# A change to a kernel

A Trainium2 kernel in raw Bass. Each change is traced through the code before it is run; then its result is given, and at the end why.

## The inputs

From the reference program:

~~~python
D_MODEL = 1024
BATCH = 1
SEQ = 256
DEPTH = 1
HEAD_DIM = 64
N_FOX_HEADS = 8
N_DSA_HEADS = 8
N_IDX_HEADS = 4
IDX_DIM = 64
TOPK_MAX = 256
Q_BLOCK = 128
N_BUCKETS = 32
MAX_DISTANCE = 128
D_FF = 4 * D_MODEL
EPS = 1e-6
FOX_W = N_FOX_HEADS * HEAD_DIM
DSA_W = N_DSA_HEADS * HEAD_DIM
SPLIT_SIZES = [
    FOX_W, FOX_W, FOX_W,
    N_FOX_HEADS,
    DSA_W, DSA_W, DSA_W,
    N_IDX_HEADS * IDX_DIM,
    IDX_DIM,
    N_IDX_HEADS,
    D_MODEL, D_MODEL,
]
D_IN = int(sum(SPLIT_SIZES))
SPLIT_POINTS = [int(v) for v in np.cumsum(SPLIT_SIZES)[:-1]]
DEPTH_2 = 2
CHUNK = 64
MEM_LEN = 256
N_A_LAYERS = DEPTH_2 // 2
N_B_LAYERS = DEPTH_2 - N_A_LAYERS
MEM_HEADS = 4
MEM_HEAD_DIM = 64
MEM_W = MEM_HEADS * MEM_HEAD_DIM
MAIN_W = D_MODEL - MEM_W
CONV_W = MAIN_W
CONV_K = 3
DIFF_HEAD_DIM = 64
DIFF_HEADS = MAIN_W // (2 * DIFF_HEAD_DIM)
DIFF_QK = DIFF_HEADS * DIFF_HEAD_DIM
ROPE_DIM = DIFF_HEAD_DIM // 4
ROPE_THETA = 500000.0
D_FF_2 = 4 * D_MODEL
SUBLN_EPS = 1e-5
def setup_inputs(seed=0):
    out = dict(first_inputs(seed))
    for name, value in second_inputs(seed + 1).items():
        if name != "x":
            out[name + "_2"] = value
    return out
def setup_inputs(seed=0):
    import zlib
    import numpy as np
    out = dict(_drawn_inputs(seed))
    spreads = {}
    factors = {'g_norm1': 3.106,
     'b_forget': 4.674,
     'g_norm2': 2.995,
     'norm_mlp_2': 4.221,
     'b_q_norm_2': 8.0,
     'b_lam_2': 3.909,
     'b_subln_2': 8.0,
     'kv_norm_2': 6.675,
     'k_norm_2': 8.0,
     'mem_norm_2': 8.0,
     'mem_q_norm_2': 8.0,
     'mem_k_norm_2': 8.0}
    for name, (base, spread) in spreads.items():
        noise = np.random.default_rng([zlib.crc32(name.encode()), seed]).standard_normal(out[name].shape)
        drawn = base * np.exp(spread * noise) if base else spread * noise
        out[name] = __import__('jax').numpy.asarray(drawn.astype(out[name].dtype))
    for name, factor in factors.items():
        out[name] = (out[name] * factor).astype(out[name].dtype)
    return out
~~~

## The kernel

This version passes the check below. Parts that the changes do not touch are left out, as marked.

~~~python
from contextlib import ExitStack
import numpy as np
import concourse.bass as bass
from concourse import mybir
F32 = mybir.dt.float32
F32R = mybir.dt.float32r
ALU = mybir.AluOpType
ACT = mybir.ActivationFunctionType
AX = mybir.AxisListType
P = 128
T = 256
TT = T // P
D = 1024
KT = D // P
HD = 64
HEADS = 8
# ... lines 17 to 24 left out
EPS = 1e-6
# ... lines 26 to 29 left out
C_QF, C_KF, C_VF, C_F = 0, 512, 1024, 1536
C_QD, C_KD, C_VD = 1544, 2056, 2568
C_QI, C_KI, C_WI = 3080, 3336, 3400
# ... lines 33 to 39 stand in the diff
MLP_LOOPS = 3
BODY = 8
ADA_UNITS = 24
ADA_FIRST = 8
# ... lines 44 to 53 left out
def plan_units(w):
    units = []
    def n_unit(name, src, col, user, pieces=None):
# ... lines 57 to 59 left out
    def k_unit(name, src, row, col, user=None):
        rows = src[row:row + 512, col:col + 512].rearrange("(k p) n -> p k n", p=P)
# ... lines 62 to 108 left out
    mlp("mlp2", w["w_up"][1], w["w_down"][1])
    return units
# ... lines 111 to 117 stand in the diff
        + [f"{what}{h - (what == 'oT')}" for h in range(1, DIFF_HEADS) for what in ("pv", "oT")] + ["oT5", "sum7"])
# ... lines 119 to 125 stand in the diff
G_FOX, G_DSA, G_M0, G_M1 = 0, 4, 8, 10
class Count:
# ... lines 128 to 141 left out
def host_tables():
    t = np.arange(P)
    ident = np.eye(P, dtype=np.float32)
# ... lines 145 to 150 left out
    half = 8
# ... lines 152 to 164 left out
    large = 16 + (np.log(np.maximum(n, 1).astype(np.float32) / np.float32(16)) / np.float32(np.log(8.0))
                  * np.float32(16)).astype(np.int32)
    bucket = np.where(n < 16, n, np.minimum(large, 31))
    buckets = np.zeros((33, 384), np.float32)
# ... lines 169 to 175 stand in the diff
    slot_of, value_of, slot_count = {}, {}, [0] * RING
    for i, (kind, n) in enumerate(loads):
        slot_count[i % RING] += 16 * (len(units[n][2]) if kind == "w" else 1)
        slot_of[kind, n], value_of[kind, n] = i % RING, slot_count[i % RING]
    assert all(slot_of["w", n] == n % RING for n in range(N_MLP0, N_UNITS))
    lin_bank, before, evac_value = [], [], []
    emptied, order = {"a": 0, "v": 0}, []
# ... lines 183 to 189 left out
    misc_no = {name: i for i, name in enumerate(MISC)}
    power_no = {name: i for i, name in enumerate(POWERS)}
    spread_no = {name: i for i, name in enumerate(SPREAD)}
# ... lines 193 to 199 left out
    with ctx:
        def sb(name, shape, dt=F32):
            return ctx.enter_context(nc.sbuf_tensor(name, shape, dt))
        def sem(name):
            return ctx.enter_context(nc.semaphore(name))
# ... lines 205 to 207 left out
        xT = sb("xT", [P, KT, T])
        h_hi = sb("h_hi", [P, KT, T], F32R)
        h_lo = sb("h_lo", [P, KT, T], F32R)
        u_hi = sb("u_hi", [P, KT, T], F32R)
        u_lo = sb("u_lo", [P, KT, T], F32R)
        fresh = sb("fresh", [P, 2, 512])
        qk = sb("qk", [P, 8, T])
        v_tok = sb("v_tok", [P, TT, 512])
        big = sb("big", [P, 16, T])
        head_bias = sb("head_bias", [P, HEADS, 384])
        idx = sb("idx", [P, 384])
        probs = sb("probs", [P, 2, 512])
        probsT = sb("probsT", [P, 2, 512])
        y_tok = sb("y_tok", [P, TT, 512])
# ... lines 222 to 228 stand in the diff
        ada_late = sb("ada_late", [P, 2, T])
        stat = sb("stat", [P, 96])
        top8 = sb("top8", [P, 2, 8])
        minus_half = sb("minus_half", [P, 1])
        rel = sb("rel", [P, 8])
        def flat(t, a, b):
# ... lines 235 to 245 stand in the diff
        lam_in = big[:, 9, :].rearrange("p (a d) -> p a d", a=4)
        diff_v = flat(big, 0, 6).rearrange("p (t n) -> p t n", t=TT)
        diff_q = big[:, 10:16, :]
        chunk_mask = head_bias[:, 4, :]
# ... lines 250 to 275 stand in the diff
        f_in, f_exp, f_ln, f_ready, sel_ready, f_bc, f_copied, fox_bias = (sem(s) for s in (
            "f_in", "f_exp", "f_ln", "f_ready", "sel_ready", "f_bc", "f_copied", "fox_bias"))
        idx_mm, idx_relu, idx_added, picked, dsa_bias = (sem(s) for s in (
            "idx_mm", "idx_relu", "idx_added", "picked", "dsa_bias"))
        score_mm, score_max, exp_done, turned, turned_copied, y_turned, y_copied = (sem(s) for s in (
            "score_mm", "score_max", "exp_done", "turned", "turned_copied", "y_turned", "y_copied"))
        branch_done, half_done = sem("branch_done"), sem("half_done")
# ... lines 283 to 289 stand in the diff
        block = ctx.enter_context(nc.Block())
        @block.sync
        def _(sp):
# ... lines 293 to 298 left out
            def slot_free(kind, n):
# ... lines 300 to 302 left out
                kind, m = loads[i]
                if kind == "w":
                    sp.wait_ge(lo_w, m + 1)
                elif m < ADA_FIRST:
                    sp.wait_ge(ada_used, m + 1)
                else:
                    sp.wait_ge(ada_part_sum, m - ADA_FIRST + 1)
            def load_unit(n):
                slot_free("w", n)
                for at, src in units[n][2]:
                    sp.dma_start(slot_view(n, at, src.shape[-1]), src).then_inc(raw_full[slot_of["w", n]], 16)
            def load_ada(a):
# ... lines 315 to 317 left out
                sp.dma_start(w_raw[:, s, :].rearrange("p (k n) -> p k n", k=KT), cols).then_inc(raw_full[s], 16)
# ... lines 319 to 321 left out
            def load_mlp(n0, up, down):
# ... lines 323 to 326 left out
                with sp.Fori(0, MLP_LOOPS) as turn:
                    for k in range(BODY):
# ... lines 329 to 333 left out
                        sp.wait_ge(lo_w, free)
# ... lines 335 to 337 left out
                        else:
                            c0 = 512 * (k % 2)
                            sp.dma_start(w_raw[:, n % RING, :].rearrange("p (j k n) -> p j k n", j=1, k=4),
                                         down_rows[:, bass.ds(at, 1), :, c0:c0 + 512]).then_inc(raw_full[n % RING], 16)
# ... lines 342 to 350 stand in the diff
            sp.dma_start(buckets[0:33, :], tables["buckets"]).then_inc(small_in, 16)
            load(("a", 3), ("w", 15))
            sp.wait_ge(misc_read, misc_no["row"] + 1)
            sp.dma_start(bass.AP(bias_dram.tensor, bias_dram.offset, [[P * SKEW, HEADS], [SKEW, P], [1, 384]]),
                         bias_row[0:HEADS, :].unsqueeze(1).to_broadcast([HEADS, P, 384])).then_inc(bias_out, 16)
            sp.wait_ge(bias_out, 16)
            sp.wait_ge(ada_ready, 1)
# ... lines 358 to 364 left out
            sp.dma_start(flat(big, 6, 9)[:, 0:2 * T + P], tables["rope"]).then_inc(late_in, 16)
            sp.dma_start(big[:, 9, :], vectors["b_lam"].partition_broadcast(P)).then_inc(late_in, 16)
            sp.dma_start(chunk_mask, tables["chunks"]).then_inc(late_in, 16)
# ... lines 368 to 377 stand in the diff
            def mm(dst, lhsT, rhs, start, stop):
                return pe.matmul(dst, lhsT, rhs, start=start, stop=stop, skip_group_check=True)
            def into_misc(name):
                if misc_no[name]:
                    pe.wait_ge(misc_read, misc_no[name])
            def start_unit(n, turn):
                pe.wait_ge(lo_w, n + 1 if turn is None else turn * BODY + (n + 1))
                if before[n]:
                    user, value = before[n]
                    pe.wait_ge(evac_a if user == "a" else evac_v, value if turn is None else turn * 4 + value)
            def product(n, hi, lo, first_tile=0, banks=None, start=True, turn=None, bank_order=False, job=None,
# ... lines 389 to 402 left out
                for at, (kt, nt, i) in enumerate(steps):
                    if job is not None and kt % 2 == 0 and nt == 0 and i != 2:
                        pair = (kt - tiles_first) % kts // 2
                        pe.wait_ge(fresh_lo if i == 1 else fresh_hi, job + pair + 1)
# ... lines 407 to 425 left out
            def ada_row_unit(a):
                slot = slot_of["a", a]
                tiles = w_raw[:, slot, :].rearrange("p (k n) -> p k n", k=KT)
                pe.wait_ge(raw_full[slot], value_of["a", a])
                if a % 2 == 0 and a:
                    pe.wait_ge(ada_copied, a // 2)
                for kt in range(KT):
                    last = mm(ps_ada[0:1, (a % 2) * T:(a % 2) * T + T], vec[:, V_C + kt:V_C + kt + 1], tiles[:, kt, :],
                              kt == 0 and a % 2 == 0, kt == KT - 1)
                last.then_inc(ada_used, 1)
            def ada_columns(a):
# ... lines 437 to 439 left out
                last.then_inc(ada_done, 1)
            def ada_unit(a):
                pe.wait_ge(ada_part_sum, a - ADA_FIRST + 1)
                if a == ADA_FIRST:
                    pe.wait_ge(ada_ready, 1)
                for nt in range(2):
                    last = mm(ps_ada[:, 2 * a + nt:2 * a + nt + 1], ada_late[:, a % 2, nt * P:nt * P + P], ones[:, 0:1],
                              True, True)
                last.then_inc(ada_done, 1)
# ... lines 449 to 455 stand in the diff
                                  q == 0 and i == 0 and tt == 0, q == 3 and i == 1)
                last.then_inc(misc_full if q == 3 else sq_used, 1)
            def spread_sum(s, bank):
                name = f"sum{s}"
                pe.wait_ge(root_ready, power_no[name] + 1)
                if bank is ps_ada:
                    pe.wait_ge(spread_read, spread_no[name])
                for tt in range(TT):
                    at = root_at[name] + tt
                    last = mm(bank[:, tt * P:tt * P + P], root[:, at:at + 1].to_broadcast([P, P]), ident, True, True)
                last.then_inc(spread_full, 1)
            def qk_squares(name, n):
                into_misc("qk." + name)
                pe.wait_ge(evac_a, evac_value[n])
# ... lines 470 to 473 left out
                last.then_inc(misc_full, 1)
            def spread_qk(name, bank):
                name = "qk." + name
                pe.wait_ge(root_ready, power_no[name] + 1)
                if bank is ps_ada:
                    pe.wait_ge(spread_read, spread_no[name])
# ... lines 480 to 490 left out
            def to_T(dst_banks, src, sem_done, wait_q=None):
                for q, dst in enumerate(dst_banks):
                    if wait_q:
                        wait_q(q)
                    for i in range(2):
                        for tt in range(TT):
                            c0 = (2 * q + i) * P
                            last = pe.transpose(dst[:, i * T + tt * P:i * T + tt * P + P], src[:, tt, c0:c0 + P], ident)
                    last.then_inc(sem_done, 1)
# ... lines 500 to 506 left out
            def attention(name, n_pairs, q_tile, k_tile, values, blocks, span, filler):
                scores(q_tile(0), k_tile(0), span)
                for g in range(n_pairs):
                    filler(g)
                    G = pairs.up() - 1
# ... lines 512 to 522 left out
                    for odd in range(2):
                        pe.wait_ge(turned_copied, 2 * G + odd + 1)
                        for tt in range(TT):
                            mine = [(s, c0) for t, s, c0 in blocks if t == tt]
                            for i, (s, c0) in enumerate(mine):
                                at = (2 * odd + tt) * HD
                                last = mm(ps_misc[:, at:at + HD], probsT[:, odd, c0:c0 + P], values(2 * g + odd, s),
# ... lines 530 to 558 stand in the diff
                ada_columns(a)
            product_tok(3, u_hi, u_lo)
            qk_squares("mem1", 2)
            for n in range(N_IDX, N_GF):
# ... lines 563 to 571 left out
                if n == 5:
                    into_misc("wi")
                    pe.wait_ge(evac_a, evac_value[4])
                    for tt in range(TT):
                        last = pe.transpose(ps_misc[:, tt * P:tt * P + P], f_raw[:, tt * P:tt * P + P], ident)
# ... lines 577 to 583 stand in the diff
                            last = mm(acc[h][:, c0:c1], qi[base:base + HD, h // 2, tt * P:tt * P + P],
                                      ki[base:base + HD, 0:c1 - c0], True, True)
# ... lines 586 to 594 left out
                if n == 9:
                    into_misc("row")
                    pe.wait_ge(small_in, 48)
                    mm(ps_misc[0:HEADS, 0:384], rel[0:33, :], buckets[0:33, :], True, True).then_inc(misc_full, 1)
# ... lines 599 to 603 left out
            pe.wait_ge(evac_a, evac_value[11])
# ... lines 605 to 608 left out
            pe.wait_ge(misc_read, misc_no["fox3"] + 1)
# ... lines 610 to 731 left out
            pe.wait_ge(fresh_ready, J_YM1 + 1)
            pe.wait_ge(evac_a, evac_value[N_V + 2])
            d_scores(0)
            for h in range(DIFF_HEADS):
# ... lines 736 to 752 left out
                last.then_inc(misc_full, 1)
# ... lines 754 to 756 left out
            for i in range(4):
                product(N_O1 + i, u_hi, u_lo, job=J_YM1 if i == 0 else None, tiles_first=6)
                if i >= 1:
# ... lines 760 to 776 stand in the diff
                ins.then_inc(chain_a, 1)
                act.wait_ge(chain_a, 1)
# ... lines 779 to 785 left out
            def split_w(n, turn=None):
                if n >= N_UNITS:
                    return
                at = lambda value, per: value if turn is None else turn * per + value
                slot = slot_of["w", n]
                act.wait_ge(raw_full[slot], at(value_of["w", n], 32))
                if n >= RING:
                    act.wait_ge(unit_done, at(n - RING + 1, BODY))
                act.activation(w_hi[:, n % RING, :], w_raw[:, slot, :], ACT.Copy).then_inc(hi_w, 1)
                if n in ada_after:
                    scale_ada(ada_after[n])
            def split_h(job, hi, tile, turn=None, free=None):
                at = lambda value, per: value if turn is None else turn * per + value
                act.wait_ge(fresh_ready, at(job + 1, 4))
                if free:
                    act.wait_ge(unit_done, at(free, BODY))
                act.activation(flat(hi, tile, tile + 2), fresh[:, job % 2, :], ACT.Copy).then_inc(fresh_hi, 1)
            def evac(n, dst, func=ACT.Copy, scale=1.0):
                act.wait_ge(unit_done, n + 1)
                act.activation(dst, lin[lin_bank[n]][:, :], func, scale=scale).then_inc(evac_a, 1)
            def evac_qk(name, n, dst):
# ... lines 807 to 809 left out
                if i >= 2:
                    act.wait_ge(misc_full, misc_no[QK_NORMS[i - 2]] + 1)
# ... lines 812 to 819 stand in the diff
                for q in range(4):
                    act.wait_ge(xt_ready, 4 * (s - 2) + q + 1)
                    square_pair(s, q, flat(xT, 2 * q, 2 * q + 2))
            def exps(G, span, from_bank=False):
                for odd in range(2):
# ... lines 825 to 828 left out
                    for tt, (c0, c1) in enumerate(span):
                        at = 2 * odd + tt
                        last = act.activation(probs[:, odd, c0:c1], (acc[odd] if from_bank else probs[:, odd, :])[:, c0:c1],
                                              ACT.Exp, bias=stat[:, S_NMAX + at:S_NMAX + at + 1],
                                              accum_out=stat[:, S_SUM + 4 * (G % 2) + at:S_SUM + 4 * (G % 2) + at + 1])
                    last.then_inc(exp_done, 1)
            def copy_turned(name, g, G, width):
                before_me = misc_no[f"{name}{g}"]
                for odd in range(2):
                    h = 2 * G + odd
                    act.wait_ge(turned, h + 1)
                    if g >= 1:
                        act.wait_ge(misc_full, before_me)
# ... lines 842 to 866 stand in the diff
            split_w(0)
# ... lines 868 to 889 stand in the diff
            split_w(5)
            evac(3, flat(mem_v[:, 1], 0, 2))
# ... lines 892 to 898 stand in the diff
            evac(5, v_tok[:, 0, :], scale=HD ** -0.5)
            act.wait_ge(f_in, 1)
            link(act.activation(f_low[64:64 + HEADS, :], f_low[64:64 + HEADS, :], ACT.Exp))
            act.activation(f_low[64:64 + HEADS, :], f_low[64:64 + HEADS, :], ACT.Ln, bias=1.0).then_inc(f_ln, 1)
            split_w(9)
            evac(6, flat(qk, 0, 2), scale=HD ** -0.5)
            act.wait_ge(misc_full, misc_no["qk.mem1"] + 1)
            for h in range(IDX_HEADS):
# ... lines 907 to 909 left out
                act.activation(probs[:, h % 2, 0:384], acc[h][:, 0:384], ACT.Relu).then_inc(idx_relu, 1)
# ... lines 911 to 914 left out
            for q in range(4):
                act.wait_ge(f_bc, 4)
                act.activation(head_bias[:, 2 * q:2 * q + 2, 128:384], acc[q][:, :].rearrange("p (h s) -> p h s", h=2),
                               ACT.Copy, scale=-1.0).then_inc(f_copied, 1)
            split_w(12)
            evac(9, flat(qk, 6, 8))
            for n in (10, 11):
# ... lines 922 to 924 left out
                act.activation(v_tok[:, :, c0:c0 + 256], lin[lin_bank[n]][:, :].rearrange("p (t c) -> p t c", t=TT),
                               ACT.Copy).then_inc(evac_a, 1)
# ... lines 927 to 967 left out
            def mlp(n0, job_u, ahead=AHEAD):
                def up_step(n, step, turn=None, first=0):
                    at = lambda value, per: value if turn is None else turn * per + value
                    job = job_u + 2 * step
# ... lines 972 to 1050 left out
            def d_exps(h):
                act.wait_ge(d_max, h + 1)
                for m in range(2):
                    p = head_bias[:, 2 * (h % 2) + m, :]
                    for tt, (c0, c1) in enumerate(CAUSAL_SPAN):
                        at = 4 * (h % 2) + 2 * m + tt
                        last = act.activation(p[:, c0:c1], p[:, c0:c1], ACT.Exp, bias=stat[:, S_DNMAX + at:S_DNMAX + at + 1],
                                              accum_out=stat[:, S_DSUM + at:S_DSUM + at + 1])
# ... lines 1059 to 1061 left out
            for h in range(DIFF_HEADS):
                act.wait_ge(d_turned, h + 1)
                if h >= 2:
                    act.wait_ge(misc_full, misc_no[f"pv{h - 2}"] + 1)
                act.activation(probsT[:, h % 2, 0:384], ps_ada[:, 0:384], ACT.Copy).then_inc(d_copied, 1)
# ... lines 1067 to 1077 left out
            for i in range(4):
                if i < 3:
                    split_w(N_O1 + i + AHEAD)
                act.wait_ge(xt_ready, 20 + i + 1)
                square_pair(7, i, flat(xT, 2 * i, 2 * i + 2))
# ... lines 1083 to 1093 stand in the diff
                pool.wait_ge(fresh_hi, job + 1 if turn is None else turn * 4 + (job + 1))
                pool.tensor_tensor(flat(lo, tile, tile + 2), fresh[:, job % 2, :], flat(hi, tile, tile + 2).bitcast(F32),
                                   ALU.subtract).then_inc(fresh_lo, 1)
            def power(name):
                pool.wait_ge(misc_read, misc_no[name] + 1)
                at, width = root_at[name], 2 if name.startswith("sum") else 8
                pool.tensor_tensor(root[:, at:at + width], root[:, at:at + width],
                                   minus_half[:, 0:1].to_broadcast([P, width]), ALU.pow).then_inc(root_ready, 1)
# ... lines 1102 to 1110 left out
            def link(ins):
                ins.then_inc(chain_g, 1)
                pool.wait_ge(chain_g, chain.up())
            def ada_unit(a):
                tiles = w_raw[:, slot_of["a", a], :].rearrange("p (k n) -> p k n", k=KT)
                pool.wait_ge(ada_scaled, a - ADA_FIRST + 1)
                for half in (4, 2):
                    link(pool.tensor_tensor(tiles[:, 0:half, :], tiles[:, 0:half, :], tiles[:, half:2 * half, :], ALU.add))
                if a >= ADA_FIRST + 2:
                    pool.wait_ge(ada_done, a - 1)
# ... lines 1121 to 1138 stand in the diff
            for a in range(ADA_FIRST, 14):
                ada_unit(a)
# ... lines 1141 to 1143 left out
            pool.tensor_tensor(head_bias[:, :, 2 * P:3 * P], head_bias[:, :, 2 * P:3 * P], mask, ALU.add).then_inc(fox_bias, 1)
# ... lines 1145 to 1150 left out
            pool.wait_ge(score_max, HEADS)
            pool.tensor_tensor(head_bias[:, :, 0:P], toeplitz[:, :, P:2 * P], idx[:, 0:P].unsqueeze(1).to_broadcast([P, HEADS, P]),
                               ALU.add)
            pool.tensor_tensor(head_bias[:, :, P:3 * P], toeplitz, idx[:, P:3 * P].unsqueeze(1).to_broadcast([P, HEADS, 2 * P]),
                               ALU.add).then_inc(dsa_bias, 1)
# ... lines 1156 to 1211 left out
        def _(dve):
            chain = Count()
            def link(ins):
                ins.then_inc(chain_v, 1)
                dve.wait_ge(chain_v, chain.up())
            def split_w(n, turn=None):
                if n >= N_UNITS:
                    return
                dve.wait_ge(hi_w, n + 1 if turn is None else turn * BODY + (n + 1))
                dve.tensor_tensor(w_lo[:, n % RING, :], w_raw[:, slot_of["w", n], :], w_hi[:, n % RING, :].bitcast(F32),
                                  ALU.subtract).then_inc(lo_w, 1)
            def from_misc(name):
                dve.wait_ge(misc_full, misc_no[name] + 1)
            def mean_square(name, eps=EPS):
                from_misc(name)
                width, count = (2, D) if name.startswith("sum") else (8, HD)
                dve.tensor_scalar(root[:, root_at[name]:root_at[name] + width], ps_misc[:, 0:width], 1.0 / count, eps,
                                  ALU.mult, ALU.add).then_inc(misc_read, 1)
            def fresh_slot(job):
# ... lines 1231 to 1242 stand in the diff
                        for i in range(2):
                            k = 2 * q + i
                            last = dve.tensor_scalar(dst[:, i * T:i * T + T], dst[:, i * T:i * T + T], shift[:, k:k + 1], None,
                                                     ALU.add)
                    last.then_inc(fresh_ready, 1)
            def rstd_read():
                dve.drain().then_inc(spread_read, 1)
            def qk_scale(name, dst, gain, bank):
                dve.wait_ge(spread_full, spread_no["qk." + name] + 1)
# ... lines 1252 to 1254 left out
            def rope_add(name, dst):
# ... lines 1256 to 1258 left out
                last.then_inc(misc_read, 1)
                dve.wait_ge(misc_read, misc_no["rope." + name] + 1)
                i = rope_no["rope." + name]
                dve.wait_ge(rope_cos, i + 1)
                dve.tensor_tensor(dst, rope_sin, rope_cosines[:, i % 2, :], ALU.add).then_inc(rope_done, 1)
# ... lines 1264 to 1281 left out
            def attended(name, g, G, y_free=None):
# ... lines 1283 to 1286 left out
                for odd in range(2):
                    for tt in range(TT):
                        at, c0 = 2 * odd + tt, (2 * g + odd) * HD
                        last = dve.tensor_scalar(y_tok[:, tt, c0:c0 + HD], ps_misc[:, at * HD:at * HD + HD],
                                                 stat[:, S_INV + at:S_INV + at + 1], None, ALU.mult)
                last.then_inc(misc_read, 1)
# ... lines 1293 to 1325 stand in the diff
            dve.wait_ge(ada_ready, 1)
# ... lines 1327 to 1333 stand in the diff
            split_w(5)
            split_w(6)
# ... lines 1336 to 1339 left out
            dve.wait_ge(evac_a, evac_value[4])
            dve.wait_ge(small_in, 48)
# ... lines 1342 to 1349 left out
            last.then_inc(misc_read, 1)
            dve.wait_ge(f_ln, 1)
            link(dve.scalar_tensor_tensor(out=z, in0=z, scalar=0.0, in1=low, op0=ALU.min, op1=ALU.subtract))
            dve.tensor_tensor_scan(f_cum[64:64 + HEADS, :], ones[64:64 + HEADS, 0:1].to_broadcast([HEADS, T]), z, 0.0,
                                   ALU.mult, ALU.add).then_inc(f_ready, 1)
            dve.wait_ge(f_ready, 1)
            split_w(9)
            for h in range(IDX_HEADS):
# ... lines 1358 to 1360 left out
                for tt, (c0, c1) in enumerate(CAUSAL_SPAN):
                    wi = stat[:, S_WI + 4 * tt + h:S_WI + 4 * tt + h + 1]
# ... lines 1363 to 1533 left out
            for i in range(3):
# ... lines 1535 to 1537 left out
                dst = fresh_slot(J_CONV + i)
# ... lines 1539 to 1652 left out
            def o_take(h):
                job = J_DIFF + h // 2
                from_misc(f"oT{h}")
                dst = fresh_slot(job)[:, (h % 2) * T:(h % 2) * T + T]
                dve.tensor_scalar(dst, ps_misc[:, 0:T], vec[:, V_SUBLN:V_SUBLN + 1], None, ALU.mult).then_inc(misc_read, 1)
                if h % 2:
                    dve.drain().then_inc(fresh_ready, 1)
# ... lines 1660 to 1678 left out
            dve.wait_ge(spread_full, spread_no["sum7"] + 1)
            normed(J_H7, vec[:, V_MLP + 8:V_MLP + 16], ps_ada)
            rstd_read()
            mlp(N_MLP2, J_MLP2, ahead=AHEAD - 1)
# ... lines 1683 to 1693 stand in the diff
    from concourse import mybir as _mybir
    from concourse.bass_utils import run_bass_kernel_spmd as _run
    nc = _bacc.Bacc("TRN2", target_bir_lowering=False, num_devices=1)
    arrays = {}
    def give(name, a):
# ... lines 1699 to 1710 stand in the diff
~~~

## The check

Each version is built for the chip and then run in the instruction-level simulator with its race detector on. The run must end, and the outputs must be finite and agree with the reference within bounds. A version can fail by a data race, a semaphore race, a deadlock, NaN or inf, wrong values, a read of memory that it has not written, or a refusal by the build. The simulator fills memory that was never written with NaN and refuses most reads of bytes that still belong to an earlier tile.

## Change 1, to the kernel above

~~~diff
--- before.py
+++ after.py
@@ -33,7 +33,7 @@
 C_GF, C_GD = 3404, 4428
 V_C, V_ADA, V_G1, V_G2, V_GF, V_MIX, V_MLP, V_KV, V_MEM = 0, 8, 56, 64, 72, 80, 96, 112, 120
 V_CONV, V_SUBLN, V_BQ, V_K, V_MQ, V_MK = 128, 146, 147, 148, 149, 151
-VEC_ROWS2 = 25
+V_COLUMNS = 153
 RING = 4
 AHEAD = 3
 FF_STEPS = FF // 512
@@ -111,7 +111,7 @@
 N_MEM, N_IDX, N_FOX, N_GF, N_DSA, N_GD, N_BR, N_OUT, N_MLP0 = 0, 4, 6, 12, 16, 22, 26, 30, 34
 N_QM0, N_CONV, N_O0, N_MLP1, N_K, N_Q, N_V, N_O1, N_MLP2 = 66, 67, 76, 80, 112, 115, 119, 122, 126
 N_UNITS = 158
-MISC = (["vec", "qk.mem0", "sum1", "qk.mem1", "wi", "row"] + [f"fox{g}" for g in range(4)]
+MISC = (["sum0", "sum1", "qk.mem0", "qk.mem1", "wi", "row"] + [f"fox{g}" for g in range(4)]
         + [f"dsa{g}" for g in range(4)] + ["sum2", "sum3", "sum4", "qk.qm0", "mem0.0", "mem0.1", "sum5", "sum6",
            "qk.k0", "qk.k1", "qk.k2", "rope.k0", "qk.qm1", "rope.k1", "qk.q0", "rope.k2", "qk.q1", "qk.q2", "rope.q0",
            "rope.q1", "mem1.0", "rope.q2", "mem1.1", "pv0"]
@@ -119,7 +119,7 @@
 POWERS = [m for m in MISC if m[:3] in ("sum", "qk.")]
 QK_NORMS = [m for m in MISC if m.startswith("qk.")]
 ROPES = [m for m in MISC if m.startswith("rope.")]
-SPREAD = ["sum1", "qk.mem0", "qk.mem1"] + [m for m in POWERS if m not in ("sum1", "qk.mem0", "qk.mem1")]
+SPREAD = POWERS
 J_MEM, J_H1, J_FOX, J_DSA, J_MERGED, J_H2, J_MLP0 = 0, 4, 8, 10, 12, 16, 20
 J_H4, J_YM0, J_CONV, J_H5, J_MLP1 = 36, 40, 41, 44, 48
 J_KV, J_MIX1, J_YM1, J_DIFF, J_H7, J_MLP2 = 64, 68, 72, 73, 76, 80
@@ -169,7 +169,7 @@
     buckets[bucket, np.arange(384)] = dist >= 0
     buckets[32] = np.where(dist >= 0, 0, MASKED)
     return {"consts": consts, "chunks": chunks, "rope": rope, "buckets": buckets}
-def two_blocks(nc, x, w, vectors, tables, out):
+def two_blocks(nc, x, mem, w, vectors, tables, out):
     units = plan_units(w)
     assert len(units) == N_UNITS
     loads = plan_loads()
@@ -222,7 +222,7 @@
         mem_k = sb("mem_k", [P, 2, 2, T])
         mem_v = sb("mem_v", [P, 2, TT, MEM_W])
         consts = sb("consts", [P, 4 * P])
-        vec = sb("vec", [P, 2 * P])
+        vec = sb("vec", [P, V_COLUMNS])
         ada = sb("ada", [P, 48])
         gs = sb("gs", [P, 2, KT])
         root = sb("root", [P, root_columns])
@@ -235,11 +235,9 @@
             return t[:, a:b, :].rearrange("p a n -> p (a n)")
         ident, ones, heads2, causal = (consts[:, i * P:i * P + P] for i in range(4))
         ada_row = flat(big, 0, 8)[0:1, :]
-        mem_tok = flat(qk, 0, 8).rearrange("p (t n) -> p t n", t=TT)
-        x_tok = flat(head_bias, 0, HEADS)[:, 0:TT * D].rearrange("p (t n) -> p t n", t=TT)
-        out_tok = x_tok
+        memT = qk
         qi, ki = v_tok[:, 0, :].rearrange("p (a n) -> p a n", a=2), v_tok[:, 1, 0:T]
-        f_cum, rows, f_raw, f_low = y_tok[:, 0, 0:T], y_tok[:, 0, T:2 * T], y_tok[:, 1, 0:T], y_tok[:, 1, T:2 * T]
+        f_cum, f_raw, f_low = y_tok[:, 0, 0:T], y_tok[:, 1, 0:T], y_tok[:, 1, T:2 * T]
         buckets, bias_row = probsT[:, 0, 0:384], probsT[:, 1, 0:384]
         toeplitz = big[:, 8:16, :]
         cosT, sinT, perm = big[:, 6, :], big[:, 7, :], big[:, 8, 0:P]
@@ -250,26 +248,24 @@
         rope_sin = flat(head_bias, 0, 2)[:, 0:2 * T]
         rope_cosines = flat(head_bias, 5, 8)[:, 0:4 * T].rearrange("p (a n) -> p a n", a=2)
         head_ones = heads2.rearrange("p (h d) -> p h d", d=HD)[:, :, 0]
-        S_MEM, S_WI, S_MAX, S_NMAX, S_SUM, S_INV, S_DOT, S_LAM, S_NLAM = 0, 8, 16, 20, 24, 32, 36, 38, 40
+        S_WI, S_MAX, S_NMAX, S_SUM, S_INV, S_DOT, S_LAM, S_NLAM = 8, 16, 20, 24, 32, 36, 38, 40
         S_DMAX, S_DNMAX, S_DSUM, S_DINV, S_OSS, S_ORSTD = 44, 52, 60, 68, 76, 80
         bank = [ctx.enter_context(nc.psum_tensor(f"bank{i}", [P, 512], F32)) for i in range(8)]
         lin, acc, ps_ada, ps_misc = bank[0:2], bank[2:6], bank[6], bank[7]
         SKEW = 384 + 1
         bias_dram = nc.dram_tensor("bias_rows", (HEADS, P * SKEW), F32, kind="Internal").ap()
         raw_full = [sem(f"raw_full{s}") for s in range(RING)]
-        consts_in, rows_in, mem_in, x_in, small_in = (sem(s) for s in (
-            "consts_in", "rows_in", "mem_in", "x_in", "small_in"))
+        consts_in, vec_in, x_in, small_in = (sem(s) for s in ("consts_in", "vec_in", "x_in", "small_in"))
+        mem_in = [sem(f"mem_in{i}") for i in range(2)]
         bias_out, bias_in, late_in, y_out = (sem(s) for s in ("bias_out", "bias_in", "late_in", "y_out"))
         hi_w, lo_w, unit_done, evac_a, evac_v = (sem(s) for s in ("hi_w", "lo_w", "unit_done", "evac_a", "evac_v"))
         fresh_ready, fresh_hi, fresh_lo = sem("fresh_ready"), sem("fresh_hi"), sem("fresh_lo")
         chain_v, chain_a, chain_g = sem("chain_v"), sem("chain_a"), sem("chain_g")
         misc_full, misc_read = sem("misc_full"), sem("misc_read")
-        filled, vec_ready = sem("filled"), sem("vec_ready")
-        mem_sq, mem_var, mem_rstd, mem_scaled, mem_turned = (sem(s) for s in (
-            "mem_sq", "mem_var", "mem_rstd", "mem_scaled", "mem_turned"))
+        vec_ready = sem("vec_ready")
         ada_used, ada_copied, ada_scaled, ada_part_sum = (sem(s) for s in (
             "ada_used", "ada_copied", "ada_scaled", "ada_part_sum"))
-        ada_done, ada_ready, x_turned = sem("ada_done"), sem("ada_ready"), sem("x_turned")
+        ada_done, ada_ready = sem("ada_done"), sem("ada_ready")
         xt_ready, sq_ready, sq_used, root_ready, spread_full, spread_read = (sem(s) for s in (
             "xt_ready", "sq_ready", "sq_used", "root_ready", "spread_full", "spread_read"))
         qk_normed, rope_cos, rope_done = (sem(s) for s in ("qk_normed", "rope_cos", "rope_done"))
@@ -283,7 +279,6 @@
         lam_dots, lam_exp = sem("lam_dots"), sem("lam_exp")
         d_score, d_max, d_exp, mixed, d_turned, d_copied, o_copied, o_sq, o_var, o_rstd, o_scaled = (sem(s) for s in (
             "d_score", "d_max", "d_exp", "mixed", "d_turned", "d_copied", "o_copied", "o_sq", "o_var", "o_rstd", "o_scaled"))
-        out_turned, out_copied = sem("out_turned"), sem("out_copied")
         CAUSAL_BLOCKS, CAUSAL_SPAN = [(0, 0, 0), (1, 0, 128), (1, 1, 256)], [(0, 128), (128, 384)]
         FULL_BLOCKS, FULL_SPAN = [(0, 0, 0), (0, 1, 128), (1, 0, 256), (1, 1, 384)], [(0, 256), (256, 512)]
         ada_after = {loads[i - 1][1]: a for i, (kind, a) in enumerate(loads) if kind == "a" and a >= ADA_FIRST}
@@ -342,9 +337,11 @@
                 for n in range(n0 + 30, n0 + 32):
                     load_unit(n)
             sp.dma_start(consts[:, :], tables["consts"]).then_inc(consts_in, 16)
-            sp.dma_start(mem_tok, vectors["mem"].rearrange("(t p) d -> p t d", p=P)).then_inc(mem_in, 16)
+            for half in range(2):
+                sp.dma_start(memT[:, 4 * half:4 * half + 4, :], mem[:, 4 * half:4 * half + 4, :]).then_inc(mem_in[half], 16)
+            sp.dma_start(vec[:, :], tables["vec"]).then_inc(vec_in, 16)
             load(("w", 0), ("a", 0))
-            sp.dma_start(x_tok, x.rearrange("(t p) d -> p t d", p=P)).then_inc(x_in, 16)
+            sp.dma_start(xT[:, :, :], x).then_inc(x_in, 16)
             load(("w", 1), ("w", 2))
             sp.dma_start(rel[0:32, :], vectors["rel_bias"].rearrange("(b h) -> b h", h=HEADS)).then_inc(small_in, 16)
             sp.dma_start(rel[64:64 + HEADS, 0:1], vectors["b_forget"].rearrange("(h o) -> h o", o=1)).then_inc(small_in, 16)
@@ -368,10 +365,10 @@
             for n in range(N_K, N_MLP2):
                 load_unit(n)
             load_mlp(N_MLP2, w["w_up"][1], w["w_down"][1])
-            for tt in range(TT):
-                sp.wait_ge(out_copied, 2 * tt + 2)
-                sp.dma_start(out.rearrange("(t p) d -> p t d", p=P)[:, tt, :], out_tok[:, tt, :]).then_inc(y_out, 16)
-            sp.wait_ge(y_out, 32)
+            for q in range(4):
+                sp.wait_ge(xt_ready, 24 + q + 1)
+                sp.dma_start(out[:, 2 * q:2 * q + 2, :], xT[:, 2 * q:2 * q + 2, :]).then_inc(y_out, 16)
+            sp.wait_ge(y_out, 64)
         @block.tensor
         def _(pe):
             pairs = Count()
@@ -449,7 +446,7 @@
             def add_squares(s, q):
                 if q == 0:
                     into_misc(f"sum{s}")
-                pe.wait_ge(sq_ready, 4 * (s - 1) + q + 1)
+                pe.wait_ge(sq_ready, 4 * s + q + 1)
                 for i in range(2):
                     for tt in range(TT):
                         last = mm(ps_misc[:, tt:tt + 1], probs[:, q % 2, i * T + tt * P:i * T + tt * P + P], ones[:, 0:1],
@@ -530,29 +527,21 @@
                                           i == 0, i == len(mine) - 1)
                     last.then_inc(misc_full, 1)
             pe.wait_ge(consts_in, 16)
-            pe.wait_ge(rows_in, 16 * 19)
-            pe.transpose(ps_misc[:, 0:P], rows[:, 0:P], ident)
-            pe.transpose(ps_misc[:, P:2 * P], rows[:, P:2 * P], ident).then_inc(misc_full, 1)
-            pe.wait_ge(mem_scaled, 2)
-            to_T(acc, mem_tok, mem_turned)
+            for q in range(4):
+                add_squares(0, q)
+            spread_sum(0, acc[0])
             pe.wait_ge(vec_ready, 1)
             product(0, u_hi, u_lo, job=J_MEM)
             ada_row_unit(0)
+            for q in range(4):
+                add_squares(1, q)
             product_tok(1, u_hi, u_lo)
             qk_squares("mem0", 0)
+            spread_sum(1, acc[3])
             ada_row_unit(1)
-            pe.wait_ge(x_in, 16)
-            to_T(acc, x_tok, x_turned, lambda q: pe.wait_ge(fresh_ready, q + 1))
             ada_row_unit(2)
-            add_squares(1, 0)
-            add_squares(1, 1)
             product(2, u_hi, u_lo)
-            add_squares(1, 2)
-            add_squares(1, 3)
-            for a in range(3, 6):
-                ada_row_unit(a)
-            spread_sum(1, acc[0])
-            for a in range(6, ADA_FIRST):
+            for a in range(3, ADA_FIRST):
                 ada_row_unit(a)
             pe.wait_ge(ada_copied, 4)
             for a in range(ADA_FIRST):
@@ -577,7 +566,7 @@
                     last.then_inc(misc_full, 1)
                 if n == 6:
                     pe.wait_ge(evac_a, evac_value[5])
-                    pe.wait_ge(spread_read, 3)
+                    pe.wait_ge(spread_read, 4)
                     for h in range(IDX_HEADS):
                         base = HD * (h % 2)
                         for tt, (c0, c1) in enumerate(CAUSAL_SPAN):
@@ -760,17 +749,6 @@
                     add_squares(7, i - 1)
             add_squares(7, 3)
             mlp(N_MLP2, 7, J_H7, J_MLP2)
-            for tt in range(TT):
-                for q in range(2):
-                    pe.wait_ge(xt_ready, 24 + 2 * q + 2)
-                    if tt == 1 and q == 0:
-                        pe.wait_ge(spread_read, len(SPREAD))
-                    if tt == 0 and q == 0:
-                        pe.wait_ge(evac_a, emptied["a"])
-                    dst = (lin[0], lin[1], ps_ada, ps_misc)[2 * tt + q]
-                    for i in range(4):
-                        last = pe.transpose(dst[:, i * P:i * P + P], xT[:, 4 * q + i, tt * P:tt * P + P], ident)
-                    last.then_inc(out_turned, 1)
         @block.scalar
         def _(act):
             def link(ins):
@@ -812,8 +790,8 @@
                 act.activation(probs[:, i % 2, :], lin[lin_bank[n]][:, :], ACT.Square).then_inc(evac_a, 1)
             def square_pair(s, q, src):
                 if q >= 2:
-                    act.wait_ge(sq_used, 3 * (s - 1) + q - 1)
-                elif s > 1:
+                    act.wait_ge(sq_used, 3 * s + q - 1)
+                elif s:
                     act.wait_ge(misc_full, misc_no[f"sum{s - 1}"] + 1)
                 act.activation(probs[:, q % 2, :], src, ACT.Square).then_inc(sq_ready, 1)
             def square_x(s):
@@ -842,25 +820,9 @@
                     act.activation(probsT[:, odd, 0:width], acc[2 + odd][:, 0:width], ACT.Copy).then_inc(turned_copied, 1)
             def sigmoid_unit(n, tile):
                 evac(n, flat(big, tile, tile + 2), ACT.Tanh, 0.5)
-            act.wait_ge(filled, 1)
-            at = 0
-            for name, count in (("c", 8), ("b_ada", 48), ("g_norm1", 8), ("g_norm2", 8), ("g_final", 8),
-                                ("norm_mix", 16), ("norm_mlp", 16), ("kv_norm", 8), ("mem_norm", 8)):
-                act.dma_start(rows[at:at + count, 0:P], vectors[name].rearrange("(r p) -> r p", p=P)).then_inc(rows_in, 16)
-                at += count
-            act.dma_start(rows[0:18, P:2 * P], vectors["a_conv"].rearrange("(r p) -> r p", p=P)).then_inc(rows_in, 16)
-            act.dma_start(rows[18:19, P:2 * P], vectors["b_subln"].rearrange("(r p) -> r p", p=P)).then_inc(rows_in, 16)
-            at = 19
-            for name, count in (("b_q_norm", 1), ("k_norm", 1), ("mem_q_norm", 2), ("mem_k_norm", 2)):
-                for side in range(2):
-                    act.dma_start(rows[at:at + count, P + HD * side:P + HD * side + HD],
-                                 vectors[name].rearrange("(r p) -> r p", p=HD)).then_inc(rows_in, 16)
-                at += count
-            act.wait_ge(mem_in, 16)
-            for tt in range(TT):
-                last = act.activation(flat(xT, 4 * tt, 4 * tt + 4), mem_tok[:, tt, :], ACT.Square,
-                                      accum_out=stat[:, S_MEM + tt:S_MEM + tt + 1])
-            last.then_inc(mem_sq, 1)
+            for q in range(4):
+                act.wait_ge(mem_in[q // 2], 16)
+                square_pair(0, q, flat(memT, 2 * q, 2 * q + 2))
             def copy_ada(i):
                 act.wait_ge(ada_used, 2 * i + 2)
                 act.activation(ada_row[:, 512 * i:512 * i + 512], ps_ada[0:1, :], ACT.Copy).then_inc(ada_copied, 1)
@@ -868,22 +830,18 @@
             for q in range(4):
                 split_h(J_MEM + q, u_hi, 2 * q)
             split_w(1)
+            act.wait_ge(x_in, 16)
+            for q in range(4):
+                square_pair(1, q, flat(xT, 2 * q, 2 * q + 2))
+            act.wait_ge(misc_full, misc_no["sum1"] + 1)
             evac_qk("mem0", 0, flat(mem_k[:, 0], 0, 2))
             evac(1, flat(mem_v[:, 0], 0, 2))
             copy_ada(0)
-            act.wait_ge(misc_full, misc_no["qk.mem0"] + 1)
-            act.wait_ge(mem_turned, 4)
-            for q in range(4):
-                act.wait_ge(x_turned, q + 1)
-                act.activation(flat(xT, 2 * q, 2 * q + 2), acc[q][:, :], ACT.Copy)
-                square_pair(1, q, acc[q][:, :])
-                if q == 1:
-                    split_w(2)
+            split_w(2)
             for i in range(1, 4):
                 copy_ada(i)
             split_w(3)
             split_w(4)
-            act.wait_ge(misc_full, misc_no["sum1"] + 1)
             evac_qk("mem1", 2, flat(mem_k[:, 1], 0, 2))
             for q in range(4):
                 split_h(J_H1 + q, h_hi, 2 * q)
@@ -892,7 +850,6 @@
             split_w(6)
             split_w(7)
             act.wait_ge(unit_done, 5)
-            act.wait_ge(misc_full, misc_no["vec"] + 1)
             act.activation(ki, lin[lin_bank[4]][:, 0:T], ACT.Copy)
             act.activation(f_raw, lin[lin_bank[4]][:, T:2 * T], ACT.Copy).then_inc(evac_a, 1)
             split_w(8)
@@ -1083,11 +1040,6 @@
             for q in range(4):
                 split_h(J_H7 + q, h_hi, 2 * q)
             mlp(N_MLP2, J_MLP2, AHEAD - 1)
-            for i in range(4):
-                act.wait_ge(out_turned, i + 1)
-                tt, q = i // 2, i % 2
-                act.activation(out_tok[:, tt, 512 * q:512 * q + 512], (lin[0], lin[1], ps_ada, ps_misc)[i][:, :], ACT.Copy)\
-                    .then_inc(out_copied, 1)
         @block.gpsimd
         def _(pool):
             def split_h(job, lo, hi, tile, turn=None):
@@ -1121,18 +1073,15 @@
                 pool.tensor_tensor(ada_late[:, a % 2, :], tiles[:, 0, :], tiles[:, 1, :], ALU.add).then_inc(ada_part_sum, 1)
             pool.memset(minus_half[:, :], -0.5)
             pool.memset(rel[:, :], 1.0)
-            pool.memset(rows, 0.0).then_inc(filled, 1)
-            pool.memset(f_cum, 0.0)
-            pool.wait_ge(mem_var, 1)
-            pool.tensor_tensor(stat[:, S_MEM:S_MEM + 2], stat[:, S_MEM:S_MEM + 2], minus_half[:, 0:1].to_broadcast([P, 2]),
-                               ALU.pow).then_inc(mem_rstd, 1)
-            for q in range(4):
-                split_h(J_MEM + q, u_lo, u_hi, 2 * q)
-            power("qk.mem0")
-            pool.wait_ge(x_turned, 4)
+            link(pool.memset(f_cum, 0.0))
+            pool.wait_ge(consts_in, 16)
             pool.tensor_copy(head_bias[:, :, 0:P], ident[:, 64:64 + HEADS].unsqueeze(2).to_broadcast([P, HEADS, P]))\
                 .then_inc(sel_ready, 1)
+            power("sum0")
+            for q in range(4):
+                split_h(J_MEM + q, u_lo, u_hi, 2 * q)
             power("sum1")
+            power("qk.mem0")
             for q in range(4):
                 split_h(J_H1 + q, h_lo, h_hi, 2 * q)
             power("qk.mem1")
@@ -1231,12 +1180,12 @@
                 if job >= 2:
                     dve.wait_ge(fresh_lo, job - 1)
                 return fresh[:, job % 2, :]
-            def normed(job, gains, rstd, shift=None):
+            def normed(job, gains, rstd, shift=None, src=xT):
                 for q in range(4):
                     dst = fresh_slot(job + q)
                     for i in range(2):
                         k = 2 * q + i
-                        last = dve.scalar_tensor_tensor(out=dst[:, i * T:i * T + T], in0=xT[:, k, :], scalar=gains[:, k:k + 1],
+                        last = dve.scalar_tensor_tensor(out=dst[:, i * T:i * T + T], in0=src[:, k, :], scalar=gains[:, k:k + 1],
                                                         in1=rstd[:, 0:T], op0=ALU.mult, op1=ALU.mult)
                     if shift is not None:
                         link(last)
@@ -1293,33 +1242,20 @@
             def y_copy(job, bank_no, y_no):
                 dve.wait_ge(y_turned, y_no)
                 dve.tensor_copy(fresh_slot(job), acc[bank_no][:, :]).then_inc(fresh_ready, 1)
-            from_misc("vec")
-            dve.tensor_copy(vec[:, :], ps_misc[:, 0:2 * P]).then_inc(misc_read, 1)
-            dve.wait_ge(misc_read, 1)
+            dve.wait_ge(vec_in, 16)
             dve.tensor_scalar(vec[:, V_BQ:V_BQ + 1], vec[:, V_BQ:V_BQ + 1], HD ** -0.5, None, ALU.mult)
             dve.tensor_scalar(vec[:, V_SUBLN:V_SUBLN + 1], vec[:, V_SUBLN:V_SUBLN + 1], 1.0 - LAM_INIT, None, ALU.mult)
             dve.tensor_scalar(vec[:, V_MQ:V_MQ + 2], vec[:, V_MQ:V_MQ + 2], HD ** -0.5, None, ALU.mult).then_inc(vec_ready, 1)
-            dve.wait_ge(mem_sq, 1)
-            dve.tensor_scalar(stat[:, S_MEM:S_MEM + 2], stat[:, S_MEM:S_MEM + 2], 1.0 / D, EPS, ALU.mult, ALU.add)\
-                .then_inc(mem_var, 1)
-            dve.wait_ge(mem_rstd, 1)
-            for tt in range(TT):
-                dve.tensor_scalar(mem_tok[:, tt, :], mem_tok[:, tt, :], stat[:, S_MEM + tt:S_MEM + tt + 1], None, ALU.mult)\
-                    .then_inc(mem_scaled, 1)
-            dve.wait_ge(vec_ready, 1)
+            mean_square("sum0")
+            dve.wait_ge(spread_full, spread_no["sum0"] + 1)
+            dve.wait_ge(mem_in[1], 16)
+            normed(J_MEM, vec[:, V_MEM:V_MEM + 8], acc[0], src=memT)
+            rstd_read()
             split_w(0)
-            for q in range(4):
-                dst = fresh_slot(J_MEM + q)
-                dve.wait_ge(mem_turned, q + 1)
-                for i in range(2):
-                    k = 2 * q + i
-                    last = dve.tensor_scalar(dst[:, i * T:i * T + T], acc[q][:, i * T:i * T + T], vec[:, V_MEM + k:V_MEM + k + 1],
-                                             None, ALU.mult)
-                last.then_inc(fresh_ready, 1)
             split_w(1)
+            mean_square("sum1")
             mean_square("qk.mem0")
             split_w(2)
-            mean_square("sum1")
             split_w(3)
             dve.wait_ge(ada_done, ADA_FIRST)
             dve.tensor_tensor(ada[:, 0:16], ps_ada[:, 0:16], vec[:, V_ADA:V_ADA + 16], ALU.add).then_inc(ada_ready, 1)
@@ -1327,7 +1263,7 @@
             link(dve.scalar_tensor_tensor(out=gs[:, 0, :], in0=ada[:, 8:16], scalar=1.0, in1=vec[:, V_G1:V_G1 + 8],
                                           op0=ALU.add, op1=ALU.mult))
             dve.wait_ge(spread_full, spread_no["sum1"] + 1)
-            normed(J_H1, gs[:, 0, :], acc[0], ada[:, 0:8])
+            normed(J_H1, gs[:, 0, :], acc[3], ada[:, 0:8])
             rstd_read()
             split_w(4)
             mean_square("qk.mem1")
@@ -1683,11 +1619,10 @@
 _WEIGHTS = {"w_ada": "w_ada", "w_in": "w_in", "w_branch_fox": "w_branch_fox", "w_branch_dsa": "w_branch_dsa",
             "w_out": "w_out", "w_mlp1": "w_mlp1", "w_mlp2": "w_mlp2", "a_w_in": "a_w_in_2", "b_w_q": "b_w_q_2",
             "w_kv": "w_kv_2", "w_mem_kv": "w_mem_kv_2", "w_o": "w_o_2", "w_up": "w_up_2", "w_down": "w_down_2"}
-_VECTORS = {"c": "c", "b_ada": "b_ada", "g_norm1": "g_norm1", "g_norm2": "g_norm2", "g_final": "g_final",
-            "norm_mix": "norm_mix_2", "norm_mlp": "norm_mlp_2", "kv_norm": "kv_norm_2", "mem_norm": "mem_norm_2",
-            "a_conv": "a_conv_2", "b_subln": "b_subln_2", "b_q_norm": "b_q_norm_2", "k_norm": "k_norm_2",
-            "mem_q_norm": "mem_q_norm_2", "mem_k_norm": "mem_k_norm_2", "rel_bias": "rel_bias",
-            "b_forget": "b_forget", "b_lam": "b_lam_2"}
+_VECTORS = {"rel_bias": "rel_bias", "b_forget": "b_forget", "b_lam": "b_lam_2"}
+_COLUMNS = ("c", "b_ada", "g_norm1", "g_norm2", "g_final", "norm_mix_2", "norm_mlp_2", "kv_norm_2", "mem_norm_2",
+            "a_conv_2", "b_subln_2")
+_HEAD_COLUMNS = ("b_q_norm_2", "k_norm_2", "mem_q_norm_2", "mem_k_norm_2")
 def kernel(**inputs):
     import numpy as _np
     import concourse.bacc as _bacc
@@ -1699,12 +1634,17 @@
         a = _np.ascontiguousarray(a)
         arrays[f"in_{name}"] = a
         return nc.dram_tensor(f"in_{name}", a.shape, _mybir.dt.from_np(a.dtype), kind="ExternalInput").ap()
-    x = give("x", _np.asarray(inputs["x"]).reshape(T, D))
+    def feature_major(a):
+        return _np.asarray(a).reshape(T, KT, P).transpose(2, 1, 0)
+    x = give("x", feature_major(inputs["x"]))
+    mem = give("mem", feature_major(inputs["mem_2"]))
     w = {name: give(name, inputs[key]) for name, key in _WEIGHTS.items()}
     vectors = {name: give(name, _np.asarray(inputs[key]).reshape(-1)) for name, key in _VECTORS.items()}
-    vectors["mem"] = give("mem", _np.asarray(inputs["mem_2"]).reshape(T, D))
     tables = {name: give(name, table) for name, table in host_tables().items()}
-    out = nc.dram_tensor("out_dram", (1, T, D), _mybir.dt.float32, kind="ExternalOutput").ap()
-    two_blocks(nc, x, w, vectors, tables, out.rearrange("b t d -> (b t) d"))
+    columns = [_np.asarray(inputs[key]).reshape(-1, P) for key in _COLUMNS]
+    columns += [_np.tile(_np.asarray(inputs[key]).reshape(-1, HD), (1, 2)) for key in _HEAD_COLUMNS]
+    tables["vec"] = give("vec", _np.concatenate(columns, 0).T)
+    out = nc.dram_tensor("out_dram", (P, KT, T), _mybir.dt.float32, kind="ExternalOutput").ap()
+    two_blocks(nc, x, mem, w, vectors, tables, out)
     r = _run(nc, [arrays], core_ids=[0])
-    return r.results[0]["out_dram"]
+    return r.results[0]["out_dram"].transpose(2, 1, 0).reshape(1, T, D)
~~~

### Trace

1. The diff, hunk by hunk.
 - Constants: `V_COLUMNS = 153` for `vec`; `VEC_ROWS2` goes.
 - `MISC` starts "sum0", "sum1", "qk.mem0", "qk.mem1"; `SPREAD = POWERS`.
 - `two_blocks` takes `mem`; `vec` becomes [128, 153].
 - `memT = qk`; `mem_tok`, `x_tok`, `out_tok` and `rows` go; `S_MEM` goes; semaphores `vec_in` and the pair `mem_in` arrive, many go.
 - SP: loads into `memT`, `vec`, `xT`; output straight from `xT`.
 - PE: `sq_ready` base 4*s; sums 0 and 1 early into `ps_misc`, spread to `acc[0]` and `acc[3]`; `spread_read` 4 before the index scores; final transposes go.
 - ACT: row DMAs and x copies go; squares for s = 0 and 1; `split_w(2)` moves.
 - Pool: linked memset, `sel_ready` earlier, powers reordered.
 - DVE: `normed` takes `src`; the start is rebuilt.
 - Host: feature-major `x`, `mem`, `out`; the table `vec`.

2. Host layout. `reshape(T, KT, P).transpose(2, 1, 0)` gives [128, 8, 256], element [p, k, t] = a[t, 128k+p], matching `xT` [P, KT, T]. `give` makes it contiguous. The return `transpose(2, 1, 0).reshape(1, T, D)` inverts it.

3. Does each `vec` column land where its index says? Running totals: c 8, b_ada 56, g_norm1 64, g_norm2 72, g_final 80, norm_mix 96, norm_mlp 112, kv 120, mem_norm 128, a_conv 146 (768*3/128 = 18), subln 147, then head rows 148, 149, 151, 153. These match `V_G1` 56, `V_MEM` 120, `V_CONV` 128, `V_SUBLN` 146, `V_BQ` 147, `V_K` 148, `V_MQ` 149, `V_MK` 151. `np.tile(..., (1, 2))` puts the 64 values on both halves, as the two `side` DMAs did. The eight `S_` names have eight values.

4. Square counts. `square_pair(0, q)`: q = 0, 1 wait for nothing; q = 2 waits `sq_used` 1, q = 3 waits 2. `add_squares(0, q)` waits `sq_ready` 1..4 and gives three `sq_used`, then `misc_full` 1. For s = 1, q = 0, 1 wait `misc_full` 1; q = 2 waits 3+2-1 = 4, the increment after PE has read sum1's q = 0; q = 3 waits 5. PE waits `sq_ready` 5..8. A middle case, s = 4: PE waits 17..20, and ACT's q = 2 waits 13, after 12 from s = 0..3 plus one. Halves of `probs` are never rewritten early. The next writer, `evac_qk("mem0", ...)`, stands behind `act.wait_ge(misc_full, misc_no["sum1"] + 1)` = 2.

5. `ps_misc` order. PE issues sum0, sum1, mem0 squares, mem1 squares. DVE calls `mean_square` for sum0, sum1, qk.mem0, then qk.mem1; Pool powers follow the same order. `into_misc("sum1")` waits `misc_read` 1 and `into_misc("qk.mem0")` waits 2, both given by DVE reads. No bank collision arises here. The second column's matmul of a sum lacks start, but the first cleared the bank's bits, so it overwrites; the Trainium skill's PSUM page states that rule.

6. Can the start deadlock?
 - ACT squares mem after `mem_in`; PE sums; DVE gives `misc_read` 1; Pool's `power("sum0")` gives `root_ready` 1; PE fills `acc[0]`, `spread_full` 1; DVE's `normed` runs.
 - `fresh_slot` for job 2 waits `fresh_lo` 1, from Pool's `split_h`, which follows ACT's. ACT's preceding `split_w(0)` waits only for its load. No loop.
 - DVE then does `split_w(0)` and `split_w(1)`; ACT's `split_w(1)` precedes its wait on `x_in`, whose DMA precedes w1's load.
 - PE does product 0, the ada row, sum1, unit 1 (`lo_w` 2 available), then waits for `evac_a` of unit 0. ACT reaches it once `misc_full` is 2.
 - `spread_sum(1, acc[3])` waits `root_ready` 2; Pool's `power("sum1")` needs only its finished mem splits and `misc_read` 2.
 - `copy_ada(0)` waits `ada_used` 2, from `ada_row_unit(1)` directly after. Is the moved `split_w(2)` now too late? `ada_row_unit(2)` waits `ada_copied` 1, already given; product 2 then gets `lo_w` 3 from DVE after `mean_square("qk.mem0")`, whose squares PE has issued. `copy_ada(1..3)` follow product 2 on both sides. The load plan's body is left out; the printed ranges end at w2 and resume at a3, fitting PE's use order a1, a2, w2, so w2 does not wait for itself.

7. `memT` and `xT`. DVE waits only `mem_in[1]`; is half 0 ordered? ACT waited `mem_in[0]` before its q = 0 square, and that reaches DVE through `sq_ready`, `misc_full` and `spread_full`. The next printed write to `qk`, `evac(6, flat(qk, 0, 2), ...)`, follows ACT's `split_h` jobs, which needed all four `fresh_ready`. For x, `spread_full` of sum1 carries ACT's `x_in` wait to DVE before `normed(J_H1, ...)`. Both orders hold.

8. `vec` readers. DVE waits `vec_in`; PE waits `vec_ready` before the ada rows, and that follows the DMA. The V_MEM columns are not among those scaled in place, so `normed` reads pure DMA data.

9. Pool start. Removal of `filled` raises a question: are `minus_half` and `rel` finished before use? `link(pool.memset(f_cum, 0.0))` waits on a later instruction of the same FIFO before `power`. Cores can skew by the GPSIMD page, but completion needs all eight, and each core takes the instructions in order. For `rel`, SP's DMA follows `load(("w", 1), ("w", 2))`, whose third load waits on unit 0's slot, `lo_w` 1; that `lo_w` follows `normed` and hence `power("sum0")`. The wait rests on the range reading of step 6. The `head_bias` copy waits `consts_in`, and no `x_tok` occupies those bytes now.

10. The acc banks. `acc[0]` is read by `normed`, then `rstd_read()` drains and counts 1; sum1 in `acc[3]` counts 2; mem0 and mem1 make 4, as PE's new wait before the scores. Each `scalar_tensor_tensor` has one PSUM tensor, as the PSUM page demands. The banks for `spread_qk` of mem0 and mem1 are in left-out lines; a use of `acc[3]` there cannot be ruled out or shown. `root_at` is left out too; power counts come from `POWERS`.

11. Output. s = 7 squares wait 20+i+1, so the last block's pairs are 25..28. SP waits 24+q+1 and reads tiles 2q, 2q+1. The old wait of 24+2q+2 for four tiles agrees with two tiles per count. `y_out` ends at 4*16 = 64. The removed PE and ACT tail, with SP's removed wait, takes both sides of `out_turned` and `out_copied`, leaving no orphan wait. Removing ACT's wait on "vec" is sound because no `rows` lie in `y_tok` any more.

12. Weighing. No fault is shown. The riskiest new access is DVE's read of `memT` with the rstd in `acc[0]`, closed by `dve.wait_ge(spread_full, spread_no["sum0"] + 1)`. The remaining doubt is the unseen bank of the mem spreads against `acc[3]`, which would show as a race. The forecast is a pass.

Verdict before the run: it passes the check (chance of passing: 86 in 100).

### Result

The version passed the check.

## Why change 1 passed

A near version failed with a data race:

~~~text
RaceCondition: Single-core race (core 0)
READ(minus_half) without proper synchronization with prior op WRITE(minus_half) which is Pool instruction #5, but this READ is only synchronized with Pool instructions through #4.
Prior Instruction I-8516 :  PL Memset out=[dt.float32@minus_half_set:[[1, 128], [1, 1]]] mode=Const constant=3204448256 
Current Instruction I-8522 :  PL TensorTensor wait:S[misc_read]>=1 out=[dt.float32@root_set:[[96, 128], [1, 2]]] in=[dt.float32@root_set:[[96, 128], [1, 2]], dt.float32@minus_half_set:[[1, 128], [0, 2]]] op=AluOpType.pow  update:S[root_ready]++1
~~~

From that version to this one:

~~~diff
--- before.py
+++ after.py
@@ -1074,5 +1074,5 @@
             pool.memset(minus_half[:, :], -0.5)
             pool.memset(rel[:, :], 1.0)
-            pool.memset(f_cum, 0.0)
+            link(pool.memset(f_cum, 0.0))
             pool.wait_ge(consts_in, 16)
             pool.tensor_copy(head_bias[:, :, 0:P], ident[:, 64:64 + HEADS].unsqueeze(2).to_broadcast([P, HEADS, P]))\
~~~

The place where this version could most easily have broken is Pool's start. The change removes steps near the front of that queue, including `pool.memset(rows, 0.0).then_inc(filled, 1)` and the `mem_rstd` step, and leaves `pool.memset(minus_half[:, :], -0.5)` to be read by `power("sum0")` on the same engine. The line that keeps it right is `link(pool.memset(f_cum, 0.0))`: the memset increments `chain_g`, and Pool waits for that before going on, so the two earlier memsets are also counted as done.

The near version has the plain `pool.memset(f_cum, 0.0)`. Its message names the `pow` that reads `minus_half` while waiting only on `misc_read`, and says that this read is synchronized with Pool only through #4, whereas the memset is #5. So `misc_read` vouched for nothing on Pool late enough, and program order on Pool did not count. That is the rule, and it comes from the message.

The GPSIMD page's stale-read warning concerns partitions that a different core wrote. Both operands here cover 128 partitions from the start, so each core reads what it wrote itself; a wrong value on a chip is therefore not shown.

The square counts, the order on `ps_misc` and the output waits also recount correctly.

The trace in hindsight. The forecast was right. Step 9 decided it: it asked whether `minus_half` was finished before use and closed on the linked memset. It gave the strength of that line as FIFO order plus completion on all eight cores; the message shows that queue order without a wait is not enough for the checker.

Steps 6 and 9 rested partly on the left-out body of the load plan, and step 10 left open the bank of the spreads for mem0 and mem1 against `acc[3]`. The pass settles these for the simulator: no deadlock and no race there. It settles nothing about the chip. The trace named no second fault.

To carry over. To carry over: when a change removes increments or waits from the front of a Pool queue, check that every memset whose bytes a later Pool instruction reads is still followed, before that read, by a semaphore wait that covers that memset or a later Pool compute instruction, directly or through other engines' waits, or by an explicit drain; program order alone does not satisfy the race detector.
